# A change to a kernel

A Trainium2 kernel in raw Bass. Each change is traced through the code before it is run; then its result is given, and at the end why.

## The inputs

From the reference program:

~~~python
D_MODEL = 1024
BATCH = 1
SEQ = 1024
DEPTH = 1
N_ATTN_HEADS = 8
HEAD_DIM = 64
ATTN_WIDTH = N_ATTN_HEADS * HEAD_DIM
CONV_GROUPS = 8
CONV_WIDTH = 512
CONV_K = 3
D_FF = 4 * D_MODEL
PLE_DIM = 256
Q_BLOCK = 128
EPS = 1e-6
SPLIT_SIZES = (ATTN_WIDTH, ATTN_WIDTH, ATTN_WIDTH, CONV_WIDTH, CONV_WIDTH, CONV_WIDTH, D_MODEL, D_MODEL)
SPLIT_POINTS = tuple(int(v) for v in np.cumsum(SPLIT_SIZES)[:-1])
D_IN = sum(SPLIT_SIZES)
DEPTH_2 = 2
N_MEM = 256
BLOCK_Q = 128
MIX_WIDTH = D_MODEL
MEM_WIDTH = D_MODEL // 4
MAIN_WIDTH = MIX_WIDTH - MEM_WIDTH
MEM_HEADS = 4
MEM_DIM = MEM_WIDTH // MEM_HEADS
MLA_V = 64
MLA_HEADS = MAIN_WIDTH // MLA_V
MLA_NOPE = 64
MLA_ROPE = 32
MLA_QK = MLA_NOPE + MLA_ROPE
Q_LORA = 384
KV_LORA = 256
ROPE_THETA = 10000.0
MAX_POS_OFFSET = 4096
FOX_DIM = 64
FOX_HEADS = MAIN_WIDTH // FOX_DIM
N_A = (DEPTH_2 + 1) // 2
N_B = DEPTH_2 // 2
A_IN = Q_LORA + KV_LORA + MLA_ROPE + MEM_WIDTH + MIX_WIDTH
_drawn_inputs = setup_inputs
def setup_inputs(seed=0):
    out = dict(first_inputs(seed))
    for name, value in second_inputs(seed + 1).items():
        if name != "x":
            out[name + "_2"] = value
    return out
def setup_inputs(seed=0):
    import zlib
    import numpy as np
    out = dict(_drawn_inputs(seed))
    spreads = {}
    factors = {'g_ple': 8.0,
     'norm_pre_2': 5.145,
     'norm_post_2': 7.744,
     'mem_norm_2': 8.0,
     'q_norm_a_2': 8.0,
     'kv_norm_a_2': 8.0}
    for name, (base, spread) in spreads.items():
        noise = np.random.default_rng([zlib.crc32(name.encode()), seed]).standard_normal(out[name].shape)
        drawn = base * np.exp(spread * noise) if base else spread * noise
        out[name] = __import__('jax').numpy.asarray(drawn.astype(out[name].dtype))
    for name, factor in factors.items():
        out[name] = (out[name] * factor).astype(out[name].dtype)
    return out
~~~

## The kernel

This version passes the check below. Parts that the changes do not touch are left out, as marked.

~~~python
from contextlib import ExitStack
import numpy as np
import concourse.bass as bass
from concourse import mybir
F32 = mybir.dt.float32
F32R = mybir.dt.float32r
I32 = mybir.dt.int32
ALU = mybir.AluOpType
ACT = mybir.ActivationFunctionType
AX = mybir.AxisListType
P = 128
S = 1024
D = 1024
KT = D // P
HALF = 512
N_MEM = 256
# ... lines 17 to 24 left out
SCALE_64 = 64.0 ** -0.5
# ... lines 26 to 35 left out
N_CONST = 1560
V_PRE, V_POST, V_MLP, V_POSTMLP, V_PLE = 0, 8, 16, 24, 32
V_PRE2, V_POST2, V_MEM = 40, 56, 72
# ... lines 39 to 41 left out
V_BF = 113
# ... lines 43 to 47 left out
TOTAL_SLABS = sum(N_SLABS.values())
class Tally:
# ... lines 50 to 53 left out
    def take(self, what, k=1):
        before = self.now(what)
        self.counts[what if isinstance(what, str) else id(what)] = before + k
        return before
    def next(self, what, k=1):
        return self.take(what, k) + k
def program(nc, wall, vecs, consts, xt, pt, memt, pos, spill_x, spill_o, spill_out, spill_gate, out):
# ... lines 61 to 65 left out
    con = sb("con", [P, N_CONST], F32)
# ... lines 67 to 77 left out
    with nc.sbuf_tensor("xold_t", [P, KT, S], F32) as xold_t, nc.sbuf_tensor("z_t", [P, KT, S], F32) as z_t:
# ... lines 79 to 86 left out
    hh = sb("hh", [P, KT, S], F32R)
    hl = sb("hl", [P, KT, S], F32R)
# ... lines 89 to 92 left out
    def at(unit, name, shape, dt, extra=0):
        with ExitStack() as s:
            if unit or extra:
                s.enter_context(nc.sbuf_tensor(name + "_below", [P, unit * UNIT // 4 + extra // 4], F32))
            t = s.enter_context(nc.sbuf_tensor(name, shape, dt))
        return t
# ... lines 99 to 101 left out
    x_t = at(0, "x_t", [P, KT, S], F32)
# ... lines 103 to 106 left out
    pads = [(at(8 + 4 * i, f"qp_h{i}", [P, 2, S], F32R), at(10 + 4 * i, f"qp_l{i}", [P, 2, S], F32R)) for i in range(2)]
# ... lines 108 to 150 left out
    a_row, cq_acc = at(26, "a_row", [P, S], F32), at(23, "cq_acc", [P, S], F32)
# ... lines 152 to 167 left out
    fkb, fkx, fqb, fqx = ([at(u + 4 * i, f"{n}{i}", [P, S], F32R) for i in range(2)]
                          for u, n in ((8, "fkb"), (9, "fkx"), (10, "fqb"), (11, "fqx")))
    fqr, fkr, fvt = at(4, "fqr", [P, S], F32), at(5, "fkr", [P, S], F32), at(0, "fvt", [P, S], F32)
    fvr = [at(u, f"fvr{u}", [P, 8, P], F32) for u in (6, 20)]
    fv1 = [at(u, f"fv1_{u}", [P, 8, P], F32R) for u in (7, 18)]
# ... lines 173 to 179 stand in the diff
    ps = ctx.enter_context(nc.psum_tensor("ps", [P, 2, S], F32))
    aux = ctx.enter_context(nc.psum_tensor("aux", [P, 2, HALF], F32))
    row = aux[:, :, :].rearrange("p a b -> p (a b)")
    ob = ctx.enter_context(nc.psum_tensor("ob", [P, 2, HALF], F32))
# ... lines 184 to 186 left out
    ot_out, spill_done, end_out = map(sem, ("ot_out", "spill_done", "end_out"))
    w_high, w_split, slab_begun, work_done = map(sem, ("w_high", "w_split", "slab_begun", "work_done"))
    work_free = [sem(f"work_free{i}") for i in range(2)]
    act_end, dve_end, act_chain, dve_chain = map(sem, ("act_end", "dve_end", "act_chain", "dve_chain"))
    const_ready = sem("const_ready")
    high_ready, tile_ready, tile_split = map(sem, ("high_ready", "tile_ready", "tile_split"))
    sq_ready, sq_used, rt_ready, rs_ready = map(sem, ("sq_ready", "sq_used", "rt_ready", "rs_ready"))
    msq_ready, macc_ready, mstat_done = map(sem, ("msq_ready", "macc_ready", "mstat_done"))
    nt_ready, nh_ready, norm_ready = map(sem, ("nt_ready", "nh_ready", "norm_ready"))
    upd_ready, final_ready = map(sem, ("upd_ready", "final_ready"))
# ... lines 197 to 213 left out
    fox_ready, fpiece_done, fpiece_free = map(sem, ("fox_ready", "fpiece_done", "fpiece_free"))
    fq_ready, fk_ready, fbias_ready, fqx_ready, fkx_ready, fvh_ready, fvl_ready = \
        map(sem, ("fq_ready", "fk_ready", "fbias_ready", "fqx_ready", "fkx_ready", "fvh_ready", "fvl_ready"))
    gate_out, gate_in = [sem(f"gate_out{i}") for i in range(2)], sem("gate_in")
    silu_ready = sem("silu_ready")
    block = ctx.enter_context(nc.Block())
    def barrier(eng, t, me):
        eng.drain().then_inc(me, 1)
        n = t.next("end")
        eng.wait_ge(act_end, n)
        eng.wait_ge(dve_end, n)
    SB_UNITS = []
    for pair in range(SB_PAIRS):
# ... lines 227 to 235 left out
        pair, u = divmod(step, NU // SB_PAIRS)
# ... lines 237 to 267 left out
    FOX_PARTS = {a + i: (piece, *ks) for a, piece in ((0, "v"), (9, "q"), (16, "k"))
                 for i, ks in enumerate(((0, 2), (2, 3), (3, 4), (4, 5), (5, 6), (6, 8)))}
    FOX_PARTS[7] = ("vt", 0, 8)
    FOX_OUT = {5: "v", 7: "vt", 14: "q", 21: "k"}
    def fox_number(piece, pair):
        return 4 * pair + (("v", "vt", "q", "k") if pair else ("q", "k", "v", "vt")).index(piece)
    def fox_step(step, table):
        pair, c = divmod(step + FOX_AHEAD, 2 * N_HT)
        return (table[c], pair + 1) if c in table and pair + 1 < FOX_PAIRS else (None, 0)
    FOX_ACT = {2: ("q", 1), 3: ("k", 1), 5: ("v", 1), 13: ("q", 2), 15: ("v", 2), 17: ("k", 2)}
    FOX_DVE = {2: ("bias", 1), 3: ("q", 1), 4: ("k", 1), 6: ("v", 1), 14: ("bias", 2), 15: ("q", 2), 16: ("v", 2), 18: ("k", 2)}
    def fox_build(step, table):
        pair, j = divmod(step, 2 * N_HT)
        if step >= 0 and j in table:
            what, ahead = table[j]
# ... lines 283 to 307 left out
    def _(pool):
# ... lines 309 to 321 left out
        if TOTAL_SLABS % 2:
            last = TOTAL_SLABS - 1
            split(0, (8 * last + 16, last, last + 1))
    @block.tensor
    def _(pe):
        t = Tally()
        def work():
            w = t.take("work")
            if w >= 2:
                pe.wait_ge(work_free[w % 2], w // 2)
            return w, w % 2
        def evacuated(w):
            pe.wait_ge(work_free[w % 2], w // 2 + 1)
# ... lines 335 to 359 left out
        def two_products(rh, rl, ready, begun=True, between=None, lead=0):
# ... lines 361 to 389 left out
        def transposes(src, n, slab_next=False):
# ... lines 391 to 404 left out
        def square_sums(k, ktiles, n, bank=0):
            pe.wait_ge(sq_ready, t.next(sq_ready))
            if k == 0:
                clear_sums(bank)
            column_sums(sq[t.take("sq") % 2], n, bank).then_inc(sq_used, 1)
        def tile_sums(ktiles, n, bank=0):
# ... lines 411 to 413 left out
            if ktiles > 2:
                pe.wait_ge(sq_used, first + ktiles - 1)
                column_sums(acc if ktiles == KT else cq_acc, n, bank)
            for i in range(first + max(ktiles - 1, 0) if ktiles > 2 else first, first + ktiles):
                pe.wait_ge(sq_ready, i + 1)
                column_sums(sq[i % 2], n, bank).then_inc(sq_used, 1)
        def sums_so_far(ktiles, late, bank=0):
            t.sq_first = t.take("sq", ktiles)
            t.take(sq_ready, ktiles)
            clear_sums(bank)
            pe.wait_ge(sq_used, t.sq_first + ktiles - late)
            column_sums(acc, S, bank)
# ... lines 426 to 438 stand in the diff
            pe.wait_ge(rs_ready, t.next(rs_ready))
            for j in range(n // P):
                m = pe.transpose(row[:, j * P:(j + 1) * P], rs[:, j:j + 1].broadcast_to([P, P]), ident)
                if j == 0 and slab_next:
                    m.then_inc(slab_begun, 1)
            m.then_inc(row_done, 1)
        def norm_stats(ktiles, n, slab_next=False):
            tile_sums(ktiles, n)
            norm_row(n, slab_next)
# ... lines 448 to 451 left out
        def norm_tiles(ktiles):
            base = t.take(norm_ready, ktiles)
            return lambda i: pe.wait_ge(norm_ready, base + i + 1)
# ... lines 455 to 457 left out
        ready = norm_tiles(KT)
# ... lines 459 to 526 left out
        two_products(hh, hl, ready, begun=False)
        for piece in ("v", "vt"):
# ... lines 529 to 533 left out
        for step in range(NU + 3):
# ... lines 535 to 562 left out
        def from_split(ktiles):
            base = t.take(tile_split, ktiles)
            return lambda i: pe.wait_ge(tile_split, base + i + 1)
        ready = from_split(KT)
        with_sums(lambda m: product(range(KT), hh, hl, ready=ready if m == 0 else None))
        norm_row(S, slab_next=True)
# ... lines 569 to 587 left out
        ready = from_split(2)
# ... lines 589 to 598 left out
        two_products(hh, hl, with_late_sums(norm_tiles(KT)), between=lambda: norm_row(S), lead=3)
# ... lines 600 to 606 left out
        mready, ready = norm_tiles(KT), norm_tiles(KT)
        product(range(KT), hh, hl, ready=with_late_sums(ready))
        product(range(KT), hh, hl, ready=lambda i: norm_row(S) if i == 1 else None)
# ... lines 610 to 617 left out
        def attend(heads, pieces, project, q_of, k_of, v_of, rows, keys_of, causal, bias=None):
# ... lines 619 to 639 left out
            def turn(n, j):
                if j == 0:
                    pe.wait_ge(pn_ready, t.next(pn_ready, 2))
# ... lines 643 to 652 left out
            def values(n, g, j):
# ... lines 654 to 659 left out
                last = j == keys_of(c) // 256 - 1
# ... lines 661 to 668 left out
            for now, before, piece, following in attention_steps(heads, pieces):
                groups = keys_of(before % 4) // 256 if before is not None else 0
                turned = []
                if now == 0:
                    for w in (t.now("work") - 1, t.now("work") - 2):
                        evacuated(w)
                for i in range(2):
                    if now is not None:
# ... lines 677 to 680 left out
                    project(piece, following)
                for j in range(groups):
                    values(before, turned[j], j)
                    if j + 2 < groups:
# ... lines 685 to 691 stand in the diff
                   P, lambda c: N_MEM, False)
        def gates():
            for m in range(KT):
                product(range(KT), hh, hl)
        def output(two):
            ready = from_split(KT)
            if two:
                pe.matmul(aux[:, 0, 0:8], zero_r[:, :].bitcast(F32), ones[:, 0:8], start=True, stop=True,
                          skip_group_check=True).then_inc(slab_begun, 1)
                two_products(y_h, y_l, ready)
# ... lines 702 to 708 stand in the diff
        tile_sums(3, S, 0)
        readyq, readykv = norm_tiles(3), norm_tiles(2)
        product(range(KT), hh, hl, ready=lambda i: norm_row(S) if i == 1 else None)
        tile_sums(2, S, 1)
        product(range(KT), hh, hl, ready=lambda i: norm_row(S) if i == 2 else None)
        state = {}
        for w in (t.now("work") - 2, t.now("work") - 1):
            evacuated(w)
        neg_q = neg_r[:, 0, 0:P]
        def latent_product(sl, ks, first, last, rh, rl, at_k):
# ... lines 719 to 749 left out
        def softmax(heads, max_operands, max_ready, parts, parts_ready, value_operands, value_ready, dgs):
            T, M, G = t.take("tiles", heads * N_HT), t.take("maxima", 8 * heads), t.take("sums", 2 * heads)
# ... lines 752 to 781 left out
            def values(u):
                h, i = divmod(u, N_HT)
                c, kb, n0 = HEAD_TILES[i]
                g, last = 2 * h + c, kb == 4 * c + 3
# ... lines 786 to 812 left out
        for step in range(-MLA_LEAD, 0):
            maximum(*maximum_of(step, MLA_LEAD, MLA_HEADS))
        for step in range(MLA_HEADS * N_HT + AV_LAG):
# ... lines 816 to 819 left out
            if mh is not None:
                maximum(mh, mi)
            if h + 1 < MLA_HEADS:
                if i < 3:
                    latent_q(h + 1, i)
                elif i == 4:
                    latent_kv(h + 1)
                elif i == 6:
                    latent_vt(h + 1)
# ... lines 829 to 837 stand in the diff
        pe.wait_ge(oa_taken, t.now("oa"))
        heads = 2 * FOX_PAIRS
        def fox_part(piece, a, b, pair):
            number = fox_number(piece, pair)
            if a == 0:
                if number > 0:
                    pe.wait_ge(fpiece_free, number)
                if piece != "vt":
# ... lines 846 to 857 left out
            if b == KT:
                m.then_inc(fpiece_done, 1)
# ... lines 860 to 863 left out
        def fox_parts_ready(h):
            pe.wait_ge(fqx_ready, h + 1)
            pe.wait_ge(fkx_ready, h + 1)
        maximum, scores, values = softmax(
            heads, lambda h: (fqb[h % 2], fkb[h % 2]), fox_max_ready,
            lambda h: [(fkb[h % 2], fqb[h % 2]), (fkx[h % 2], fqx[h % 2])], fox_parts_ready,
            lambda h, kb: (fv1[h % 2][:, kb, :], fvl[:, h % 2, kb, :]), lambda h: pe.wait_ge(fvl_ready, h + 1), fdg)
        for piece in ("q", "k", "v", "vt"):
            fox_part(piece, 0, KT, 0)
        for step in range(-FOX_AHEAD, heads * N_HT + AV_LAG):
# ... lines 874 to 879 left out
            part, pair = fox_step(step, FOX_PARTS)
# ... lines 881 to 887 left out
    vcol = lambda c, rows=slice(0, P): vec[rows, c:c + 1]
    ccol = lambda c, rows=slice(0, P): con[rows, c:c + 1]
    LO, HI = slice(0, 64), slice(64, P)
    @block.scalar
    def _(act):
        t = Tally()
        def work():
            w = t.take("work")
            act.wait_ge(work_done, w + 1)
            return w, w % 2
        def skip(n=1):
            t.take("work", n)
        def evacuated(w):
            act.wait_ge(work_free[w % 2], w // 2 + 1)
        def chain(ins):
            ins.then_inc(act_chain, 1)
            act.wait_ge(act_chain, t.next(act_chain))
        def copy(out_, in_, scale=1.0):
            return act.activation(out_, in_, ACT.Copy, scale=scale)
        def take_out(dst, func=ACT.Copy, n=S, **kw):
            w, slot = work()
            act.activation(dst, ps[:, slot, 0:n], func, **kw).then_inc(work_free[slot], 1)
            return w
        def square(src, n=S):
            i = t.take(sq_used)
            if i >= 2:
                act.wait_ge(sq_used, i - 1)
            act.activation(sq[i % 2][:, 0:n], src, ACT.Square).then_inc(sq_ready, 1)
        def roots(n, d, bank=0, late=0):
            act.wait_ge(sq_used, t.now(sq_used) - late)
            act.activation(rt[bank][:, 0:n // P], ob[:, bank, 0:n // P], ACT.Sqrt, bias=ccol(C_EPS), scale=1.0 / d).then_inc(rt_ready, 1)
        def norm_stats(src, ktiles, n, d, ready=None):
            for k in range(ktiles):
                if ready:
                    ready(k)
                square(src[:, k, :], n)
            roots(n, d)
# ... lines 925 to 928 left out
        def norm_tiles(ktiles, n, dst, between=None, tmp=nt):
            for k in range(ktiles):
                act.wait_ge(nt_ready, t.next(nt_ready))
                copy(dst[:, k, :], tmp[k % 2][:, 0:n]).then_inc(nh_ready, 1)
                if between:
                    between(k)
        def updated():
            base = t.take(upd_ready, KT)
            return lambda i: act.wait_ge(upd_ready, base + i + 1)
        def q_pair(q):
            w, slot = work()
            copy(q[LO, 0, :], ps[LO, slot, :], SCALE_64)
            copy(q[HI, 1, :], ps[HI, slot, :], SCALE_64).then_inc(high_ready, 1)
# ... lines 942 to 956 left out
        for piece in ("q", "k", "v", "vt"):
            w, slot = work()
            sb_take(piece, 0, slot, work_free[slot])
        for step in range(NU + 4):
# ... lines 961 to 1004 left out
            piece, _, tiles, pair, number = sb_piece(step)
# ... lines 1006 to 1009 left out
        for part in range(2):
# ... lines 1011 to 1017 left out
        base = t.take(tile_ready, KT)
# ... lines 1019 to 1032 left out
        updated_tile = updated()
# ... lines 1034 to 1064 left out
        updated_tile = updated()
# ... lines 1066 to 1076 left out
        base = t.take(tile_ready, KT)
# ... lines 1078 to 1105 left out
        spilled = [0]
# ... lines 1107 to 1111 left out
        def q_high(i):
            w = t.take("work")
            evacuated(w)
            copy(pads[i][0][LO, 0, :], q_f[i][LO, 0, :])
            copy(pads[i][0][HI, 1, :], q_f[i][HI, 1, :]).then_inc(high_ready, 1)
        def memory_out(i):
            layer, part, j = i // 6, i % 6 // 2, i % 2
# ... lines 1119 to 1122 left out
            if part == 0:
                out_ = copy(km_h[layer][:, j, :], ps[:, slot, 0:N_MEM])
            else:
                out_ = copy(vm_h[layer][:, :, j * P:(j + 1) * P], ps[:, slot, 0:N_MEM].rearrange("p (k f) -> p k f", k=2))
            out_.then_inc(high_ready, 1)
        for i in range(2):
            q_high(i)
        act.wait_ge(spill_done, spilled[0])
        for i in range(12):
            memory_out(i)
        def attend(heads, pieces, project, keys_of, tile_of, ot):
# ... lines 1134 to 1137 left out
            for now, before, piece, following in attention_steps(heads, pieces):
                groups = keys_of(before % 4) // 256 if before is not None else 0
                for i in range(2):
                    if i < groups:
                        turned()
                    if now is not None:
# ... lines 1144 to 1146 left out
                        act.wait_ge(nm_ready, t.next(nm_ready))
                        act.activation(prob[now % 2][i][:, 0:keys], ps[:, w % 2, 0:keys], ACT.Exp, bias=nm[:, j:j + 1],
                                       scale=1.0, accum_out=rsum[:, j:j + 1]).then_inc(work_free[w % 2], 1)
# ... lines 1150 to 1165 left out
                        t.take(ot_out, 16)
        def memory_attention(layer):
            def piece_out(piece, group):
                if piece.startswith("c"):
                    skip()
# ... lines 1171 to 1178 stand in the diff
            w = t.take("work")
            evacuated(w)
            act.dma_start(spill_gate[m], tiles[i % 2][:, :]).then_inc(gate_out[i % 2], 16)
        def gates_from_dram():
            for i in range(2):
                act.wait_ge(gate_out[i], 8 * t.now("gates"))
            act.dma_start(gate_t[:, :, :], spill_gate.rearrange("k p s -> p k s")).then_inc(gate_in, 16)
        def gates_and_output(gates_here):
            barrier(act, t, act_end)
            act.wait_ge(ot_out, t.now(ot_out))
            base, n_out = t.take(tile_ready, KT), t.take(out_in, KT) // 4
            def fetch(m):
                act.dma_start(go[m % 4][:, :], spill_out[m]).then_inc(out_in[m % 4], 16)
            for m in range(4):
                fetch(m)
            def residual():
                act.wait_ge(spill_done, spilled[0])
# ... lines 1196 to 1205 stand in the diff
                act.wait_ge(tile_ready, base + KT)
                copy(y_h[:, KT - 1, :], gt_late[(KT - 1) % 2][:, :]).then_inc(high_ready, 1)
                act.wait_ge(work_done, last + 1)
                residual()
            else:
                residual()
                act.wait_ge(gate_in, 16)
                for m in range(KT + 1):
                    if m < KT:
                        act.activation(gate_t[:, m, :], gate_t[:, m, :], ACT.Silu).then_inc(silu_ready, 1)
                    if m > 0:
                        act.wait_ge(tile_ready, base + m)
                        if m + 3 < KT:
                            fetch(m + 3)
                        copy(y_h[:, m - 1, :], gate_t[:, m - 1, :]).then_inc(high_ready, 1)
# ... lines 1221 to 1223 left out
        act.wait_ge(spill_done, spilled[0])
        memory_attention(0)
        act.dma_start(posi[HI, :], pos.partition_broadcast(64)).then_inc(pos_in, 16)
# ... lines 1227 to 1232 left out
        act.activation(trig[HI, :], ang[1][HI, :], ACT.Sin).then_inc(sin_ready, 1)
        roots(S, 384, 0, late=1)
# ... lines 1235 to 1241 left out
        def rope_high(high):
            copy(high[64:96, :], qf[64:96, :])
            copy(high[96:P, :], qf[64:96, :]).then_inc(high_ready, 1)
# ... lines 1245 to 1249 left out
        def latent_q_nope(h):
# ... lines 1251 to 1253 left out
            copy(qf[LO, :], ps[LO, 1, :], SCALE_MLA).then_inc(qn_ready, 1)
# ... lines 1255 to 1270 left out
        def softmax(heads, lead, dgs, sums):
            T, M, G = t.take("tiles", heads * N_HT), t.take("maxima", 8 * heads), t.take("sums", 2 * heads)
            def diagonal(h, i):
# ... lines 1274 to 1277 left out
                act.activation(dgs[:, i // 4, i % 4 * P:(i % 4 + 1) * P], ident, ACT.Identity,
                               scale=nm[:, n % 4:n % 4 + 1]).then_inc(dg_ready, 1)
# ... lines 1280 to 1294 left out
            def log_sum(u):
                g, dst = of_chunk(u)
# ... lines 1297 to 1299 left out
                act.activation(dst, ob[HI, g % 2, :], ACT.Ln).then_inc(ls_ready, 1)
            def inverse_sum(u):
                g, dst = of_chunk(u)
                act.wait_ge(ls_ready, G + g + 1)
                act.activation(dst, dst, ACT.Exp, scale=-1.0).then_inc(inv_ready, 1)
# ... lines 1305 to 1327 left out
        tile, send = softmax(MLA_HEADS, MLA_LEAD, dg, inv)
        for step in range(-MLA_LEAD, MLA_HEADS * N_HT + AV_LAG + 5):
            h, i = divmod(step, N_HT)
            tile(step)
            if step >= 0 and h + 1 < MLA_HEADS and i in parts:
# ... lines 1333 to 1367 stand in the diff
            pair, rows = h // 2, (LO, HI)[h % 2]
            act.wait_ge(fpiece_free, fox_number("vt" if what == "v" else what, pair) + 1)
            if what == "v":
                if h >= 2:
                    act.wait_ge(at_done, fox_base + N_HT * (h - 1))
                copy(fv1[h % 2][:, :, 0:64], fvr[pair % 2][:, :, h % 2 * 64:h % 2 * 64 + 64]).then_inc(fvh_ready, 1)
                return
            if h >= 2:
                act.wait_ge(st_done, fox_base + N_HT * (h - 1))
            if what == "q":
                copy(fqb[h % 2][rows, :], fqr[rows, :]).then_inc(fq_ready, 1)
# ... lines 1379 to 1392 stand in the diff
                fox_high(what, h)
            fox_send(step)
        gates_and_output(True)
    @block.vector
    def _(dve):
        t = Tally()
        def work():
            w = t.take("work")
            dve.wait_ge(work_done, w + 1)
            return w, w % 2
        def skip(n=1):
            t.take("work", n)
        def evacuated(w):
            dve.wait_ge(work_free[w % 2], w // 2 + 1)
# ... lines 1407 to 1409 left out
        def chain(ins):
            dve.wait_ge(dve_chain, link(ins))
        def low(dst, src, hi):
            return dve.tensor_tensor(dst, src, hi.bitcast(F32), ALU.subtract)
        def low_out(dst, hi, slot_src, slot):
            dve.wait_ge(high_ready, t.next(high_ready))
            low(dst, slot_src, hi).then_inc(work_free[slot], 1)
        def norm_row(n, bank=0):
            dve.wait_ge(rt_ready, t.next(rt_ready))
            dve.reciprocal(rs[:, 0:n // P], rt[bank][:, 0:n // P]).then_inc(rs_ready, 1)
            dve.wait_ge(row_done, t.next(row_done))
        def square_adder(ktiles, late=1):
            first = t.take("sq", ktiles)
            total = acc if ktiles == KT else cq_acc
            def add(k):
                if k == 1:
                    if first > 0:
                        dve.wait_ge(sq_used, first)
                    dve.wait_ge(sq_ready, first + 2)
                    dve.tensor_tensor(total[:, :], sq[first % 2][:, :], sq[(first + 1) % 2][:, :], ALU.add).then_inc(sq_used, 2)
                elif 1 < k < ktiles - late:
                    dve.wait_ge(sq_ready, first + k + 1)
                    dve.wait_ge(sq_used, first + k)
                    dve.tensor_tensor(total[:, :], total[:, :], sq[(first + k) % 2][:, :], ALU.add).then_inc(sq_used, 1)
            return add
# ... lines 1435 to 1438 left out
        def norm_tiles(src, ktiles, n, gain, hi, lo, between=None, tmp=nt):
            base = t.take(norm_ready, ktiles)
            for k in range(ktiles + 1):
                if k < ktiles:
                    if k >= 2:
                        dve.wait_ge(norm_ready, base + k - 1)
                    dve.scalar_tensor_tensor(out=tmp[k % 2][:, 0:n], in0=src[:, k, :], scalar=vcol(gain + k),
                                                 in1=row[:, 0:n], op0=ALU.mult, op1=ALU.mult).then_inc(nt_ready, 1)
                if k > 0:
                    dve.wait_ge(nh_ready, t.next(nh_ready))
                    low(lo[:, k - 1, :], tmp[(k - 1) % 2][:, 0:n], hi[:, k - 1, :]).then_inc(norm_ready, 1)
                    if between:
                        between(k - 1)
        def norm(src, ktiles, n, gain, hi, lo, bank=0):
            norm_row(n, bank)
            norm_tiles(src, ktiles, n, gain, hi, lo)
        def update(ysrc, xsrc, dst, gain, ready=upd_ready, low_part=None, squares=None):
            norm_row(S)
            before = None
            for k in range(KT + 1):
                if k < KT:
                    now = link(dve.scalar_tensor_tensor(out=ysrc[:, k, :], in0=ysrc[:, k, :], scalar=vcol(gain + k),
                                                        in1=row[:, :], op0=ALU.mult, op1=ALU.mult))
                if k > 0:
                    dve.wait_ge(dve_chain, before)
                    dve.tensor_tensor(dst[:, k - 1, :], xsrc[:, k - 1, :], ysrc[:, k - 1, :], ALU.add).then_inc(ready, 1)
                    if low_part and k > 1:
                        low_part(k - 2)
                    if squares and k > 1:
                        squares(k - 2)
                before = now
        def zero_pads(pads):
            for q in pads:
                dve.memset(q[HI, 0, :].bitcast(F32), 0.0)
                i = dve.memset(q[LO, 1, :].bitcast(F32), 0.0)
            return i
        def q_pair(q_high, q_low):
            w, slot = work()
            dve.wait_ge(high_ready, t.next(high_ready))
            for h, rows in ((0, LO), (1, HI)):
                i = dve.scalar_tensor_tensor(out=q_low[rows, h, :], in0=ps[rows, slot, :], scalar=SCALE_64,
                                             in1=q_high[rows, h, :].bitcast(F32), op0=ALU.mult, op1=ALU.subtract)
            i.then_inc(work_free[slot], 1)
        dve.wait_ge(init_in, 32)
        for dst, c in ((tri_r, C_TRI), (rest_r, C_REST), (id_r, C_ID)):
# ... lines 1484 to 1490 left out
        def sb_take(piece, pair, slot, free):
# ... lines 1492 to 1494 left out
            if piece == "q":
                q_high, q_low = pads[pair % 2]
# ... lines 1497 to 1505 left out
        for piece in ("q", "k", "v", "vt"):
            w, slot = work()
            sb_take(piece, 0, slot, work_free[slot])
        for step in range(NU + 4):
# ... lines 1510 to 1554 left out
            piece, _, tiles, pair, number = sb_piece(step)
# ... lines 1556 to 1592 left out
        def low_part(k):
# ... lines 1594 to 1598 left out
        update(y_t, x_t, x_t, V_POST, low_part=low_part)
# ... lines 1600 to 1608 left out
        for c in range(nch + 1):
# ... lines 1610 to 1618 left out
            elif c > 1:
                if c == nch:
                    squares = square_adder(KT)
                for m in range(KT):
                    w, slot = work()
                    dve.tensor_tensor(y_t[:, m, :], y_t[:, m, :], ps[:, slot, :], ALU.add).then_inc(work_free[slot], 1)
                    if c == nch and m > 1:
                        squares(m - 1)
                    if c == nch and m == 4:
                        for k in range(2):
                            dve.wait_ge(high_ready, t.next(high_ready))
# ... lines 1630 to 1632 left out
        def ple_low(k, gain=V_PLE):
            dve.wait_ge(nh_ready, t.next(nh_ready))
            dve.scalar_tensor_tensor(out=hl[:, k, :], in0=x_t[:, k, :], scalar=vcol(gain + k),
                                     in1=hh[:, k, :].bitcast(F32), op0=ALU.mult, op1=ALU.subtract).then_inc(norm_ready, 1)
        t.take(norm_ready, KT)
        update(y_t, x_t, x_t, V_POSTMLP, low_part=ple_low, squares=square_adder(KT, 2))
# ... lines 1639 to 1642 left out
        def ple_scaled(m):
            w, slot = work()
            if m >= 2:
                dve.wait_ge(tile_ready, tiles + m - 1)
            dve.tensor_tensor(pg[m % 2][:, :], ps[:, slot, :], ple_row[:, :], ALU.mult).then_inc(work_free[slot], 1)
        def ple_added(m):
            dve.wait_ge(ple_ready, m + 1)
            chain(dve.tensor_tensor(pg[m % 2][:, :], pg[m % 2][:, :], pp[m], ALU.mult))
            dve.tensor_tensor(x_t[:, m, :], x_t[:, m, :], pg[m % 2][:, :], ALU.add).then_inc(tile_ready, 1)
        tiles = KT
        squares = square_adder(KT, 2)
# ... lines 1654 to 1657 left out
        for m in range(KT):
# ... lines 1659 to 1663 left out
            if m > 1:
                squares(m - 1)
            if m == 3:
                norm_row(N_MEM, 1)
                norm_tiles(m_t, KT, N_MEM, V_MEM, m_h, m_l, tmp=mnt)
                t.take(norm_ready, KT)
            if m == KT - 2:
                for k in range(KT - 2):
                    ple_low(k, V_PRE2)
# ... lines 1673 to 1679 stand in the diff
                                             in1=a_row[rows, :], op0=ALU.mult, op1=ALU.mult)
            i.then_inc(work_free[slot], 1)
            dve.wait_ge(high_ready, t.next(high_ready))
            for h, rows in ((0, LO), (1, HI)):
                low(pads[n][1][rows, h, :], q_f[n][rows, h, :], pads[n][0][rows, h, :])
        def memory_out(i):
            layer, part, j = i // 6, i % 6 // 2, i % 2
            if part == 1:
# ... lines 1688 to 1700 left out
        def attend(heads, pieces, project, keys_of):
# ... lines 1702 to 1706 left out
            def normed(n, qi, w):
# ... lines 1708 to 1711 left out
                dve.tensor_scalar(p, p, rinv[:, i:i + 1], None, ALU.mult).then_inc(pn_ready, 1)
            def turned():
                g = t.take("pt")
                dve.wait_ge(pth_ready, t.next(pth_ready))
# ... lines 1716 to 1733 left out
        def gate_scaled(m, tiles=gt):
            if m >= 2:
                dve.wait_ge(gate_out[m % 2], 16 * (m // 2))
            scaled_out(tiles[m % 2][:, :])
        def scaled_out(dst):
            w, slot = work()
            dve.tensor_tensor(dst, ps[:, slot, :], a_row[:, :], ALU.mult).then_inc(work_free[slot], 1)
        def memory_attention(layer):
            def piece_out(piece, group):
                if piece.startswith("cq"):
                    scaled_out(cq_t[:, int(piece[2:]), :])
                elif piece.startswith("ckv"):
                    scaled_out(ckv_t[:, int(piece[3:]), :])
# ... lines 1747 to 1763 stand in the diff
                dve.wait_ge(out_in[m % 4], 16 * (n_out + m // 4 + 1))
                dve.tensor_tensor(g, g, go[m % 4][:, :], ALU.mult).then_inc(tile_ready, 1)
                dve.wait_ge(high_ready, t.next(high_ready))
                low(y_l[:, m, :], g, y_h[:, m, :]).then_inc(tile_split, 1)
# ... lines 1768 to 1775 stand in the diff
            return dve.tensor_tensor(dst[64:96, :], ps[64:96, slot, :], dst[64:96, :], ALU.add)
        dve.wait_ge(spill_done, 16)
        memory_attention(0)
        add_squares(3)
        t.take("sq", 2)
        dve.wait_ge(pos_in, 16)
        a0, a1, a2 = (a[HI, :] for a in ang)
        chain(dve.tensor_copy(a0, posi[HI, :]))
        chain(dve.tensor_scalar(a1, a0, ccol(C_INV, HI), None, ALU.mult))
        chain(dve.tensor_scalar(a2, a1, 1.0 / (2 * np.pi), None, ALU.mult))
# ... lines 1786 to 1797 left out
        w, slot = work()
        chain(dve.tensor_tensor(ps[HI, slot, :], ps[HI, slot, :], a_row[HI, :], ALU.mult))
        dve.wait_ge(sin_ready, t.next(sin_ready))
        chain(dve.tensor_scalar(trig[96:P, :], trig[96:P, :], ccol(C_SIGN, slice(96, P)), None, ALU.mult))
        rope(slot, qf).then_inc(work_free[slot], 1)
        evacuated(w)
        dve.tensor_scalar(trig[HI, :], trig[HI, :], SCALE_MLA, None, ALU.mult).then_inc(rope_made, 1)
# ... lines 1805 to 1807 left out
        def rope_low(high, rest):
            dve.wait_ge(high_ready, t.next(high_ready))
# ... lines 1810 to 1816 left out
        def latent_rope(h):
            dve.wait_ge(q_done, h + 1)
            dve.tensor_tensor(qf[HI, :], ps[HI, 1, :], trig[HI, :], ALU.mult).then_inc(rope_ready, 1)
# ... lines 1820 to 1822 left out
        def latent_k_low(h):
            dve.wait_ge(kh_ready, h + 1)
            low(ka[h % 2][1][LO, :], kvf[LO, :], ka[h % 2][0][LO, :]).then_inc(kl_ready, 1)
# ... lines 1826 to 1830 left out
        def softmax(heads, lead, sums, sent):
            T, M, G = t.take("tiles", heads * N_HT), t.take("maxima", 8 * heads), t.take("sums", 2 * heads)
# ... lines 1833 to 1838 left out
            def low_part(u):
# ... lines 1840 to 1850 left out
            def weighted(step):
# ... lines 1852 to 1860 left out
                dve.tensor_tensor(ot[rows, c * HALF:(c + 1) * HALF], ob[0:64, g % 2, :], sums[g % 2][rows, :],
                                  ALU.mult).then_inc(ot_made, 1)
# ... lines 1863 to 1865 left out
        tile, weighted = softmax(MLA_HEADS, MLA_LEAD, inv, 32)
        for step in range(-MLA_LEAD, MLA_HEADS * N_HT + AV_LAG + 2):
            h, i = divmod(step, N_HT)
            tile(step)
            if step >= 0 and h + 1 < MLA_HEADS and i in parts:
# ... lines 1871 to 1881 stand in the diff
        dve.wait_ge(ln_ready, NU + 1)
        chain(dve.scalar_tensor_tensor(out=fe[:, :], in0=fx[:, :], scalar=0.0, in1=fe[:, :], op0=ALU.min, op1=ALU.subtract))
        chain(dve.tensor_tensor_scan(out=fx[:, :], data0=fone[:, :], data1=fe[:, :], initial=0.0, op0=ALU.mult, op1=ALU.add))
        chain(dve.tensor_copy(fsum[:, :], fx[:, :]))
        fsum_f = fsum[:, :].bitcast(F32)
        chain(dve.tensor_tensor(fe[:, :], fx[:, :], fsum_f, ALU.subtract))
        chain(dve.tensor_scalar(fq_base[:, :], fsum_f, ccol(C_QH), ccol(C_QONE), ALU.mult, ALU.add))
        chain(dve.scalar_tensor_tensor(out=fq_base[:, :], in0=fe[:, :], scalar=ccol(C_QL), in1=fq_base[:, :],
                                       op0=ALU.mult, op1=ALU.add))
        chain(dve.tensor_scalar(fx[:, :], fsum_f, ccol(C_KH), ccol(C_KONE), ALU.mult, ALU.add))
        for kb, rows in ((fkb[0], HI), (fkb[1], LO)):
            dve.scalar_tensor_tensor(out=kb[rows, :], in0=fe[rows, :], scalar=ccol(C_KL, rows), in1=fx[rows, :],
                                     op0=ALU.mult, op1=ALU.add).then_inc(dve_chain, 1)
        dve.wait_ge(dve_chain, t.next(dve_chain, 2))
# ... lines 1896 to 1898 left out
        fox_base = t.now("tiles") - 2 * FOX_PAIRS * N_HT
        def fox_low(what, h):
            pair, rows, other = h // 2, (LO, HI)[h % 2], (HI, LO)[h % 2]
            if what == "bias":
                if h >= 2:
                    dve.wait_ge(st_done, fox_base + N_HT * (h - 1))
                dve.tensor_scalar(fqb[h % 2][other, :], fq_base[other, :], ccol(C_HEAD + h, other), None,
                                  ALU.mult).then_inc(fbias_ready, 1)
            elif what == "q":
                dve.wait_ge(fq_ready, h + 1)
                dve.tensor_copy(fqx[h % 2][rows, :], fqb[h % 2][rows, :].bitcast(F32))
                low(fqx[h % 2][other, :], fqr[rows, :], fqb[h % 2][rows, :]).then_inc(fqx_ready, 1)
            elif what == "k":
                dve.wait_ge(fk_ready, h + 1)
                dve.tensor_copy(fkx[h % 2][other, :], fkb[h % 2][rows, :].bitcast(F32))
                low(fkx[h % 2][rows, :], fkr[rows, :], fkb[h % 2][rows, :]).then_inc(fkx_ready, 1)
            else:
# ... lines 1916 to 1925 stand in the diff
            fox_weighted(step)
        gates_and_output(V_POST2 + 8, final_ready, True)
    ctx.close()
def tiles_of(w):
# ... lines 1930 to 1933 left out
    for at, a, b in cols:
# ... lines 1935 to 1940 left out
    for pair in range(SB_PAIRS):
# ... lines 1942 to 1973 left out
    for pair in range(FOX_PAIRS):
# ... lines 1975 to 1980 left out
    for at, g in gains:
# ... lines 1982 to 1990 left out
    before = i[:, None] < i[None, :]
# ... lines 1992 to 2041 left out
~~~

## The check

Each version is built for the chip and then run in the instruction-level simulator with its race detector on. The run must end, and the outputs must be finite and agree with the reference within bounds. A version can fail by a data race, a semaphore race, a deadlock, NaN or inf, wrong values, a read of memory that it has not written, or a refusal by the build. The simulator fills memory that was never written with NaN and refuses most reads of bytes that still belong to an earlier tile. The race detector takes semaphore waits and drains, with what follows from them, as order. Queue order serves between TensorE's matmuls and transposes, except in the row-tile case below; on another engine it does not order a compute instruction's write after an earlier compute instruction's read, whatever the distance. It also counts as data races, when nothing orders them, two engines on one PSUM bank and 32-partition quadrant, reads included; two matmuls from different row tiles of one tiling mode into one bank and quadrant; and two Pool instructions in which different Q7 cores both read or both write the same 16 partitions, the cores being counted from each operand's start partition. A wait on an engine's compute instruction covers its earlier compute instructions. Most reads of SBUF or PSUM bytes last written under another tensor's name are refused, padding included.

## Change 1, to the kernel above

~~~diff
--- before.py
+++ after.py
@@ -173,7 +173,8 @@
     fvl = at(19, "fvl", [P, 2, 8, 64], F32R)
     fq_base, fdg = at(1, "fq_base", [P, S], F32), at(2, "fdg", [P, 2, HALF], F32R)
     finv = [at(3, f"finv{i}", [P, HALF], F32, 2048 * i) for i in range(2)]
-    fx, fe, fone, fsum = at(18, "fx", [P, S], F32), at(19, "fe", [P, S], F32), at(7, "fone", [P, S], F32), at(21, "fsum", [P, S], F32R)
+    fx, fe, fone, fsum = at(18, "fx", [P, S], F32), at(19, "fe", [P, S], F32), at(7, "fone", [P, S], F32), at(4, "fsum", [P, S], F32R)
+    b_row, f_row, f_in = at(18, "b_row", [P, S], F32), at(21, "f_row", [P, S], F32), at(5, "f_in", [P, S], F32)
     y_h, y_l = at(0, "y_h", [P, KT, S], F32R), at(8, "y_l", [P, KT, S], F32R)
     gt, gt_late = ([at(u + i, f"gt{u + i}", [P, S], F32) for i in range(2)] for u in (1, 16))
     go = [at(22 + i, f"go{i}", [P, S], F32) for i in range(4)]
@@ -426,13 +427,14 @@
         def late_sum(k, bank=0):
             pe.wait_ge(sq_ready, t.sq_first + k + 1)
             column_sums(sq[(t.sq_first + k) % 2], S, bank).then_inc(sq_used, 1)
-        def with_late_sums(wait_tile, bank=0):
+        def with_late_sums(wait_tile, late=2):
             def ready(k):
-                if k == KT - 2:
-                    sums_so_far(KT, 2, bank)
-                elif k == KT - 1:
-                    late_sum(KT - 2, bank)
-                    late_sum(KT - 1, bank)
+                if k == KT - late:
+                    sums_so_far(KT, late)
+                elif k > KT - late:
+                    late_sum(k - 1)
+                if k == KT - 1:
+                    late_sum(k)
                 wait_tile(k)
             return ready
         def norm_row(n, slab_next=False):
@@ -685,7 +687,7 @@
                         turned.append(turn(before, j + 2))
         def memory_attention(layer, ready):
             if layer:
-                two_products(hh, hl, ready)
+                two_products(hh, hl, ready, between=lambda: norm_row(S))
             attend(4, MEMORY[layer], lambda piece, group: product(range(KT), hh, hl),
                    lambda h: [q[:, h % 2, :] for q in pads[h // 2]], lambda h: (km_h[layer][:, h // 2, :], km_l[layer][:, h // 2, :]),
                    lambda h, kb: (vm_h[layer][:, kb, h * 64:h * 64 + 64], vm_l[layer][:, kb, h * 64:h * 64 + 64]),
@@ -702,7 +704,7 @@
             for m in range(2 if two else 0, KT):
                 product(range(KT), y_h, y_l, ready=ready if m == 0 else None)
             tile_sums(KT, S)
-            norm_row(S)
+            norm_row(S, slab_next=two)
         memory_attention(0, None)
         product(range(KT), hh, hl)
         product(range(KT), hh, hl)
@@ -829,9 +831,7 @@
             if step >= AV_LAG:
                 values(step - AV_LAG)
         output(True)
-        norm_stats(KT, S, slab_next=True)
-        ready = norm_tiles(KT)
-        memory_attention(1, ready)
+        memory_attention(1, with_late_sums(norm_tiles(KT), 4))
         product(range(KT), hh, hl)
         for w in (t.now("work") - 2, t.now("work") - 1):
             evacuated(w)
@@ -1171,8 +1171,8 @@
                 else:
                     gate_to_dram(int(piece[4:]))
             if layer:
-                q_pair(pads[0][0])
-                q_pair(pads[1][0])
+                q_high(0)
+                q_high(1)
             attend(4, MEMORY[layer], piece_out, lambda c: N_MEM, lambda pair: MAIN_TILES + pair, ot if layer else mem_ot)
         def gate_to_dram(m, tiles=gt):
             i = t.take("gates")
@@ -1196,10 +1196,11 @@
                 act.dma_start(xold_t[:, :, :], spill_x).then_inc(xold_in, 16)
             if gates_here:
                 for m in range(KT):
+                    last = t.take("work")
+                    evacuated(last)
+                    act.activation(gt_late[m % 2][:, :], gt_late[m % 2][:, :], ACT.Silu).then_inc(silu_ready, 1)
                     if m > 0:
                         act.wait_ge(tile_ready, base + m)
-                    last = take_out(gt_late[m % 2][:, :], ACT.Silu)
-                    if m > 0:
                         copy(y_h[:, m - 1, :], gt_late[(m - 1) % 2][:, :]).then_inc(high_ready, 1)
                         if m + 3 < KT:
                             fetch(m + 3)
@@ -1333,35 +1334,31 @@
                 parts[i](h + 1)
             send(step)
         gates_and_output(False)
-        ready = updated()
-        norm_stats(x_t, KT, S, D, ready)
+        for q in pads:
+            for part in q:
+                copy(part[HI, 0, :], con[HI, 0:S], 0.0)
+                last = copy(part[LO, 1, :], con[LO, 0:S], 0.0)
+        last.then_inc(high_ready, 1)
+        updated_tile = updated()
+        for k in range(KT):
+            updated_tile(k)
+            act.activation(hh[:, k, :], x_t[:, k, :], ACT.Identity, scale=vcol(V_PRE2 + 8 + k)).then_inc(nh_ready, 1)
+            square(x_t[:, k, :])
         spill()
-        norm_tiles(KT, S, hh)
-        barrier(act, t, act_end)
-        act.wait_ge(spill_done, spilled[0])
+        roots(S, D)
         memory_attention(1)
-        w, slot = work()
+        w = t.take("work")
         act.preload_act_table_set("natural_log_exp_and_others")
-        act.activation(fx[:, :], ps[:, slot, :], ACT.Identity, bias=vcol(V_BF)).then_inc(work_free[slot], 1)
         evacuated(w)
+        chain(act.activation(fx[:, :], f_in[:, :], ACT.Identity, bias=vcol(V_BF)))
         chain(act.activation(fe[:, :], fx[:, :], ACT.Abs))
         chain(act.activation(fe[:, :], fe[:, :], ACT.Exp, scale=-1.0))
         act.activation(fe[:, :], fe[:, :], ACT.Ln, bias=ccol(C_ONE), scale=1.0).then_inc(ln_ready, 1)
         def fox_out(piece, pair):
             act.wait_ge(fpiece_done, fox_number(piece, pair) + 1)
-            if piece == "q":
-                act.wait_ge(fqx_ready, 2 * pair)
-                out_ = copy(fqr[:, :], ps[:, 1, :], SCALE_64)
-            elif piece == "k":
-                act.wait_ge(fkx_ready, 2 * pair)
-                out_ = copy(fkr[:, :], ps[:, 1, :])
-            elif piece == "v":
-                out_ = copy(fvt[:, :], ps[:, 1, :])
-            else:
-                if pair >= 2:
-                    act.wait_ge(fvl_ready, 2 * pair - 2)
-                out_ = copy(fvr[pair % 2][:, :, :], ps[:, 1, :].rearrange("p (k f) -> p k f", k=8))
-            out_.then_inc(fpiece_free, 1)
+            if pair >= 2:
+                act.wait_ge(fvl_ready, 2 * pair - 2)
+            copy(fvr[pair % 2][:, :, :], ps[:, 1, :].rearrange("p (k f) -> p k f", k=8)).then_inc(fpiece_free, 1)
         fox_tile, fox_send = softmax(2 * FOX_PAIRS, FOX_LEAD, fdg, finv)
         fox_base = t.now("tiles") - 2 * FOX_PAIRS * N_HT
         def fox_high(what, h):
@@ -1379,14 +1376,14 @@
             else:
                 copy(fkb[h % 2][rows, :], fkr[rows, :]).then_inc(fk_ready, 1)
         act.wait_ge(fox_ready, 1)
-        for piece in ("q", "k", "v", "vt"):
-            fox_out(piece, 0)
-            if piece != "v":
-                fox_high("v" if piece == "vt" else piece, 0)
+        fox_high("q", 0)
+        fox_high("k", 0)
+        fox_out("vt", 0)
+        fox_high("v", 0)
         for step in range(-FOX_AHEAD, 2 * FOX_PAIRS * N_HT + AV_LAG + 5):
             fox_tile(step)
             piece, pair = fox_step(step, FOX_OUT)
-            if piece:
+            if piece == "vt":
                 fox_out(piece, pair)
             what, h = fox_build(step, FOX_ACT)
             if what:
@@ -1673,7 +1670,7 @@
         ple_low(KT - 1, V_PRE2)
         norm_row(S)
         chain(dve.tensor_copy(a_row[:, :], row[:, :]))
-        def q_scaled(n):
+        def q_scaled(n, a_row=a_row):
             w, slot = work()
             for h, rows in ((0, LO), (1, HI)):
                 i = dve.scalar_tensor_tensor(out=q_f[n][rows, h, :], in0=ps[rows, slot, :], scalar=SCALE_64,
@@ -1747,17 +1744,21 @@
                 else:
                     gate_scaled(int(piece[4:]))
             if layer:
-                q_pair(*pads[0])
-                q_pair(*pads[1])
+                q_scaled(0, b_row)
+                q_scaled(1, b_row)
             attend(4, MEMORY[layer], piece_out, lambda c: N_MEM)
         def gates_and_output(gain, ready, gates_here):
             barrier(dve, t, dve_end)
             n_out = t.take("out_use", KT) // 4
+            tiles = 2 * KT + n_out * 4
             for m in range(KT):
                 if gates_here:
-                    w = t.take("work")
-                    evacuated(w)
+                    w, slot = work()
                     g = gt_late[m % 2][:, :]
+                    if m > 0:
+                        dve.wait_ge(tile_ready, tiles + m)
+                    dve.tensor_tensor(g, ps[:, slot, :], f_row[:, :], ALU.mult).then_inc(work_free[slot], 1)
+                    dve.wait_ge(silu_ready, KT + m + 1)
                 else:
                     g = gate_t[:, m, :]
                     dve.wait_ge(silu_ready, m + 1)
@@ -1768,8 +1769,14 @@
             skip(KT)
             add_squares(KT)
             dve.wait_ge(xold_in, 32 if gain == V_POST2 else 48)
-            squares = square_adder(KT) if ready is upd_ready else None
-            update(z_t, xold_t, x_t, gain, ready, squares=squares)
+            if gates_here:
+                update(z_t, xold_t, x_t, gain, ready)
+                return
+            def b_low(k):
+                ple_low(k, V_PRE2 + 8)
+            t.take(norm_ready, KT)
+            update(z_t, xold_t, x_t, gain, ready, low_part=b_low, squares=square_adder(KT, 4))
+            b_low(KT - 1)
         def rope(slot, dst):
             chain(dve.tensor_tensor(dst[64:96, :], ps[64:96, slot, :], trig[64:96, :], ALU.mult))
             chain(dve.tensor_tensor(ps[64:96, slot, :], ps[96:P, slot, :], trig[96:P, :], ALU.mult))
@@ -1871,11 +1878,14 @@
                 parts[i](h + 1)
             weighted(step)
         gates_and_output(V_POST2, upd_ready, False)
-        norm(x_t, KT, S, V_PRE2 + 8, hh, hl)
-        barrier(dve, t, dve_end)
-        zero_pads(pads[0] + pads[1])
+        norm_row(S)
+        chain(dve.tensor_copy(b_row[:, :], row[:, :]))
+        dve.wait_ge(high_ready, t.next(high_ready))
         memory_attention(1)
-        w = t.take("work")
+        w, slot = work()
+        dve.wait_ge(spill_done, 32)
+        dve.tensor_tensor(f_in[:, :], ps[:, slot, :], b_row[:, :], ALU.mult).then_inc(work_free[slot], 1)
+        chain(dve.tensor_copy(f_row[:, :], b_row[:, :]))
         for i in range(2):
             dve.wait_ge(gate_out[i], 16 * KT // 2)
         chain(dve.memset(fone[:, :], 1.0))
@@ -1916,10 +1926,27 @@
                 dve.wait_ge(fvh_ready, h + 1)
                 low(fvl[:, h % 2, :, :], fvr[pair % 2][:, :, h % 2 * 64:h % 2 * 64 + 64],
                     fv1[h % 2][:, :, 0:64]).then_inc(fvl_ready, 1)
-        for what in ("bias", "q", "k", "v"):
-            fox_low(what, 0)
+        def fox_out(piece, pair):
+            dve.wait_ge(fpiece_done, fox_number(piece, pair) + 1)
+            if piece == "q":
+                dve.wait_ge(fqx_ready, 2 * pair)
+                out_ = dve.scalar_tensor_tensor(out=fqr[:, :], in0=ps[:, 1, :], scalar=SCALE_64, in1=f_row[:, :],
+                                                op0=ALU.mult, op1=ALU.mult)
+            else:
+                if piece == "k":
+                    dve.wait_ge(fkx_ready, 2 * pair)
+                dst = fkr if piece == "k" else fvt
+                out_ = dve.tensor_tensor(dst[:, :], ps[:, 1, :], f_row[:, :], ALU.mult)
+            out_.then_inc(fpiece_free, 1)
+        fox_low("bias", 0)
+        for piece in ("q", "k", "v"):
+            fox_out(piece, 0)
+            fox_low(piece, 0)
         for step in range(-FOX_AHEAD, 2 * FOX_PAIRS * N_HT + AV_LAG + 2):
             fox_tile(step)
+            piece, pair = fox_step(step, FOX_OUT)
+            if piece and piece != "vt":
+                fox_out(piece, pair)
             what, h = fox_build(step, FOX_DVE)
             if what:
                 fox_low(what, h)
~~~

### Trace

1. The diff, hunk by hunk.
 - Buffers: `fsum` moves from unit 21 to 4; new `b_row` at 18, `f_row` at 21, `f_in` at 5, all [P, S] F32.
 - PE `with_late_sums` gets `late`; `memory_attention` runs `norm_row(S)` between its two products; `output` passes `slab_next=two`; the separate second-layer `norm_stats` goes, replaced by `with_late_sums(norm_tiles(KT), 4)`.
 - ACT: `q_pair` becomes `q_high`; the late gates apply `Silu` in SBUF on `gt_late` after `evacuated(last)`; pads are zeroed on ACT; `hh` comes from `x_t` by a scaled Identity; its barrier before `memory_attention(1)` goes, as does DVE's; `fx` comes from `f_in`; `fox_out` keeps only "vt".
 - DVE: `q_scaled` takes a row; the late gate is scaled by `f_row`; `update` gets `b_low` and a 4-late adder; `b_row`, `f_in` and `f_row` are made; `fox_out` for q, k and v moves here.

2. Late sums. Is the `sq_used` count still 8? `square_adder(KT, 4)` acts for k = 1, 2, 3 and increments 2 + 1 + 1 = 4. PE at k = 4 waits `sq_used >= first + 4` and sums `acc`. At k = 5 it does `late_sum(4)`, at k = 6 `late_sum(5)`, at k = 7 both `late_sum(6)` and `late_sum(7)`. That gives 4 + 4 = 8, which `roots(S, D)` waits for. For the default `late=2`, k = 6 sums `acc` and k = 7 does 6 and 7, as before.

3. Can that pipeline stall? ACT `square` 6 needs `sq_used >= first + 5`, so `late_sum(4)`. PE issues it in `ready(5)`, before `wait_tile(5)`. `square` 7 needs `late_sum(5)`, in `ready(6)`, after `wait_tile(5)`; tile 5 needs only `nh_ready` 5, which ACT raises before square 5. `b_low(7)` needs nh 7, issued after square 6, and square 6 does not need tile 7. It drains.

4. Pads zeroed without the barrier. They lie on units 8 to 15, where `y_l` lies. Could PE still read `y_l`? The later ACT work depends on squares of the output and on `roots`, whose `sq_used` is raised by PE after all products, but the tail of `gates_and_output` is left out. The DVE `norm_row(S)` inside `update` needs `rt_ready`, and `updated_tile` comes only after the zeroing; whether ACT issued `roots` before the zeroing rests on lines 1221 to 1223. It remains unseen. The zeroing raises `high_ready` once, and DVE has one added wait for it before `memory_attention(1)`, so the tally agrees.

5. `f_in` on unit 5 and `fsum` on unit 4 lie under `x_t` (units 0 to 7). Who still reads `x_t`? The spill DMA: DVE waits `spill_done` 32. ACT squares are complete before `rs` exists, since `roots` waits for every sum. DVE's own reads in `b_low` precede `norm_ready`, which PE waited for, and PE's `work_done` is waited for in `work()`. These reads close.

6. `b_row` on unit 18 and `fx` on unit 18. Both are [P, S] F32 from `at(18, ...)`, hence the same 4096 bytes per partition. DVE issues, in order:
 `dve.tensor_tensor(f_in[:, :], ps[:, slot, :], b_row[:, :], ALU.mult).then_inc(work_free[slot], 1)`
 `chain(dve.tensor_copy(f_row[:, :], b_row[:, :]))`.
 ACT issues `w = t.take("work")`, the table preload, `evacuated(w)`, then `chain(act.activation(fx[:, :], f_in[:, :], ...))`.
 `evacuated(w)` waits `work_free[w % 2] >= w // 2 + 1`, which is the increment of the `f_in` instruction. Does this cover the copy? The copy comes after that increment, and a wait on a compute instruction covers it and the compute instructions before it, not later ones.

7. Is there another edge from the copy to ACT? The copy increments `dve_chain`, and only DVE waits on that in these lines. The next ACT wait is `act_chain`, its own, after the `fx` write is issued. The table preload carries no semaphore. The old code had no `b_row` and so no such reader; `fx` was written straight from PSUM. So ACT may write unit 18 while DVE still reads `b_row` from it. The Trainium skill's architecture page says that engines run in parallel and meet only through semaphores, and that unsynchronised access to one memory is a hazard. This is an unordered read and write on every schedule, and could also corrupt `f_row`.

8. `f_row` on unit 21. Fox's `fvr` uses unit 20 and `fv1` units 7 and 18, so 21 stays free of the printed fox buffers; `go` starts at 22. `fv1` at 18 is h odd, after `fx`. No further clash in the printed buffers.

9. DVE `fox_out`. "q" waits `fpiece_done`, then reads PSUM slot 1 and `f_row`, one PSUM input each, which is legal. `fpiece_free` is now raised by DVE for q, k and v and by ACT for vt. With pair 0 order q, k, v, vt, PE waits `fpiece_free >= number` before each new piece, so pieces alternate one at a time and the increments are serial. ACT `fox_high("q")` waits `fpiece_free` 1, raised by DVE's `fqr`. `fvt` is read by PE after `fpiece_free`. It holds.

10. The final gates. DVE iteration m: `work()`, scale into `g` with `work_free`, wait `silu_ready`, multiply with `tile_ready`, then `dve.wait_ge(high_ready, ...)` and `low(y_l[:, m, :], ...)`. ACT iteration m: `evacuated(last)`, Silu, and only for m > 0 `tile_ready` and the copy to `y_h[:, m - 1, :]`. Trip by hand: ACT m = 0 does Silu 0; DVE m = 0 multiplies and waits for `y_h[:, 0, :]`. ACT m = 1 first waits `evacuated(w1)`, which needs DVE's scaling at m = 1. DVE is held at m = 0 by `high_ready`, and the copy that raises it stands behind ACT's wait. Neither moves: a second fault, a cycle. The old code escaped because ACT's `take_out` needed PE only.

11. Ranking. Both faults are certain from the printed lines. The unit 18 race sits right after `memory_attention(1)`, before the fox attention; the cycle is in `gates_and_output(True)`, the last phase. The race detector meets the race in a run that has not yet stalled. The forecast is a data race between ACT's write of `fx` and DVE's read of `b_row`, with a hang behind it if the race were not reported first.

Verdict before the run: it fails with a data race (chance of passing: 2 in 100).

### Result

The version failed with a data race.

~~~text
RaceCondition: Single-core race (core 0)
WRITE(fx) without proper synchronization with prior op READ(b_row) which is DVE instruction #1415, but this WRITE is only synchronized with DVE instructions through #1414.
Prior Instruction I-24310 : DVE TensorCopy out=[dt.float32@f_row_set:[[1024, 128], [1, 1024]]] in=[dt.float32@b_row_set:[[1024, 128], [1, 1024]]]  update:S[dve_chain]++1
Current Instruction I-19826 : ACT Activation wait:S[work_free0]>=168 out=[dt.float32@fx_set:[[1024, 128], [1, 1024]]] in=[dt.float32@f_in_set:[[1024, 128], [1, 1024]], dt.float32@vec_set+113:[[114, 128], [1, 1]], 1, 0] func=ActivationFunctionType.Identity  update:S[act_chain]++1
~~~

## Trying a fix

Step 7 found this race: ACT's write of `fx` meets DVE's read of `b_row`, instruction #1415, while the wait `work_free0 >= 168` covers DVE only through #1414, the `f_in` product. The copy must precede that increment. Step 10's cycle in the late gates is mended too, by copying `y_h` before `evacuated(last)`.

~~~diff
--- before.py
+++ after.py
@@ -1197,7 +1197,4 @@
             if gates_here:
                 for m in range(KT):
-                    last = t.take("work")
-                    evacuated(last)
-                    act.activation(gt_late[m % 2][:, :], gt_late[m % 2][:, :], ACT.Silu).then_inc(silu_ready, 1)
                     if m > 0:
                         act.wait_ge(tile_ready, base + m)
@@ -1205,4 +1202,7 @@
                         if m + 3 < KT:
                             fetch(m + 3)
+                    last = t.take("work")
+                    evacuated(last)
+                    act.activation(gt_late[m % 2][:, :], gt_late[m % 2][:, :], ACT.Silu).then_inc(silu_ready, 1)
                 act.wait_ge(tile_ready, base + KT)
                 copy(y_h[:, KT - 1, :], gt_late[(KT - 1) % 2][:, :]).then_inc(high_ready, 1)
@@ -1885,6 +1885,6 @@
         w, slot = work()
         dve.wait_ge(spill_done, 32)
+        chain(dve.tensor_copy(f_row[:, :], b_row[:, :]))
         dve.tensor_tensor(f_in[:, :], ps[:, slot, :], b_row[:, :], ALU.mult).then_inc(work_free[slot], 1)
-        chain(dve.tensor_copy(f_row[:, :], b_row[:, :]))
         for i in range(2):
             dve.wait_ge(gate_out[i], 16 * KT // 2)
~~~

With the copy first, `evacuated(w)` covers both reads of `b_row`, and no count changes. In the late gates each `y_h` copy now needs only the product already made, so DVE can reach its next scaling; `gt_late` reuse stays ordered through `high_ready` and `tile_ready`. The fox phase with `fox_out` on DVE, the lifetime of `f_row` on unit 21 and DVE's writes to units 16 and 17 have not run yet, and left-out buffers may clash there. Chance of passing: 66 in 100.

The patched version passed the check.

The run confirms that the patched version meets no race and runs to its end in the simulator; it was not run on a chip. The patch cures the race by moving the signal behind the last read of `b_row`. The `f_in` product now starts after the copy, and ACT's next Silu stands behind the previous `y_h` copy. No run tested the late-gate hunk alone: step 10's cycle rests on the code. No other place to mend shows.

## Why change 1 failed

By the check's rule, a wait on an engine's compute instruction covers that instruction and its earlier compute instructions, never a later one. Before the change no `b_row` shared unit 18 with `fx`, and ACT filled `fx` straight from PSUM.

The late gates of change 1 broke a second rule: a wait must not stand in front of the signal that its own producer is waiting for. Before the change `take_out` waited for PE's product, so ACT did not need DVE's next scaling.

The Trainium skill's architecture overview says engines run in parallel and meet only through semaphores, so a chip is exposed too: `f_row` could take `fx` values and spoil the Fox projections and gates. Whether the timing would show it is not run.

The trace in hindsight. Steps 6 and 7 decided the result, and the message confirms both.

Step 10's cycle also holds by the code, but no run showed the hang: the race stopped the failing version first, and the patched version no longer has that order of waits.

Steps 4 and 9 rested partly on left-out lines. The patched version's pass leaves no simulator fault at either place.

To carry over. When a buffer shares its address with another engine's next output, check, for each engine that reads the old name, that some wait before the new write follows from its last reader or, where the readers are compute instructions, from a later compute instruction or drain of that engine, not only from an earlier one.
